# A change to a kernel

A Trainium2 kernel in raw Bass. Each change is traced through the code before it is run; then its result is given, and at the end why.

## The inputs

From the reference program:

~~~python
D_MODEL = 1024
BATCH = 1
SEQ = 512
DEPTH = 1
DEC_BATCH = 8
DEC_SEQ = 4
PAST_LEN = 4096
PAGE_SIZE = 128
S5_WIDTH = D_MODEL // 2
S5_GROUP = 16
S5_GROUPS = S5_WIDTH // S5_GROUP
S5_STATE = 64
MLA_HEADS = 8
QK_NOPE = 64
QK_ROPE = 32
V_DIM = 64
Q_LORA = 384
KV_LORA = 256
ROPE_BASE = 10000.0
Q_BLOCK = 128
D_FF = 2816
NORM_EPS = 1e-6
IN_WIDTH = S5_WIDTH + Q_LORA + KV_LORA + QK_ROPE + 2 * D_MODEL
SPLITS = (S5_WIDTH, S5_WIDTH + Q_LORA, S5_WIDTH + Q_LORA + KV_LORA,
          S5_WIDTH + Q_LORA + KV_LORA + QK_ROPE, S5_WIDTH + Q_LORA + KV_LORA + QK_ROPE + D_MODEL)
kernel_name = "hybrid_s5_mla_macaron_step"
~~~

The reference program's inputs, by name, type and shape:

~~~text
x_prompt: float32 [1, 512, 1024]
x_sample: float32 [8, 4, 1024]
cache_latent: float32 [1, 320, 128, 256]
cache_k_rope: float32 [1, 320, 128, 32]
state_ssm_re: float32 [1, 8, 32, 64]
state_ssm_im: float32 [1, 8, 32, 64]
page_table: int32 [8, 32]
g_ffn1: float32 [1, 1024]
w_ffn1_gate: float32 [1, 1024, 2816]
w_ffn1_up: float32 [1, 1024, 2816]
w_ffn1_down: float32 [1, 2816, 1024]
g_mix: float32 [1, 1024]
w_in: float32 [1, 1024, 3232]
s5_a_re: float32 [1, 32, 64]
s5_a_im: float32 [1, 32, 64]
s5_log_dt: float32 [1, 32]
s5_b_re: float32 [1, 32, 64, 16]
s5_b_im: float32 [1, 32, 64, 16]
s5_c_re: float32 [1, 32, 16, 64]
s5_c_im: float32 [1, 32, 16, 64]
s5_d: float32 [1, 32, 16]
w_glu: float32 [1, 512, 512]
b_glu: float32 [1, 512]
w_a_out: float32 [1, 512, 1024]
g_q: float32 [1, 384]
w_uq: float32 [1, 384, 8, 96]
g_kv: float32 [1, 256]
w_uk: float32 [1, 256, 8, 64]
w_uv: float32 [1, 256, 8, 64]
w_b_out: float32 [1, 512, 1024]
w_out: float32 [1, 1024, 1024]
g_ffn2: float32 [1, 1024]
w_ffn2_gate: float32 [1, 1024, 2816]
w_ffn2_up: float32 [1, 1024, 2816]
w_ffn2_down: float32 [1, 2816, 1024]
g_final: float32 [1024]
~~~

## The kernel

This version passes the check below. Parts that the changes do not touch are left out, as marked.

~~~python
import math
import numpy as np
import concourse.bass as bass
from concourse import mybir
FP = mybir.dt.float32
FR = mybir.dt.float32r
U32 = mybir.dt.uint32
I32 = mybir.dt.int32
ALU = mybir.AluOpType
ACT = mybir.ActivationFunctionType
AX = mybir.AxisListType
P = 128
D_MODEL, SEQ, DEC_BATCH, DEC_SEQ = 1024, 512, 8, 4
NEW = DEC_BATCH * DEC_SEQ
TOK = SEQ + NEW
HALF = TOK // 2
KC = D_MODEL // P
D_FF = 2816
BLOCKS = (12, 10)
S5_WIDTH, S5_GROUP, S5_GROUPS, S5_STATE = 512, 16, 32, 64
UC = S5_WIDTH // P
ST = S5_GROUPS * S5_STATE // P
SEG = 128
NSEG = SEQ // SEG
H, NOPE, ROPE, VD = 8, 64, 32, 64
Q_LORA, KV_LORA = 384, 256
QC, LC = Q_LORA // P, KV_LORA // P
PAGE, N_PAGES = 128, 32
HT = H * DEC_SEQ
GRP = 4
UNIT = 8
UJ = UNIT // GRP
UPB = N_PAGES // UNIT
SCALE = float(np.float32((NOPE + ROPE) ** -0.5))
EPS = 1e-6
MASKED = -1e30
WCH = 12
NRAW = 4
ROUND = 1.5 * 2.0 ** 23
TWO_PI = (6.28125, float(np.float32(2 * math.pi - 6.28125)),
          float(np.float32(2 * math.pi - 6.28125 - float(np.float32(2 * math.pi - 6.28125)))))
PI = 3.1415925
def build(nc, a):
    mem = {}
    base = 16512
    def at(name, shape, dt, offset):
        mem[name] = nc.alloc_sbuf_tensor_at(name, [P] + list(shape), dt, offset=offset)
        return mem[name]
    cursor = [base]
    def new(name, shape, dt=FP):
        off = cursor[0]
        size = 4 * int(np.prod(shape))
        cursor[0] = off + -(-size // 32) * 32
        at(name, shape, dt, off)
        return mem[name]
    def region(size):
        off = cursor[0]
        cursor[0] += size
        return off
    T4 = TOK * 4
    h = new("h", [KC, TOK])
    rstd = new("rstd", [TOK])
    ring_at = cursor[0]
    raw = new("raw", [NRAW, WCH, P])
    w_hi = new("w_hi", [2, WCH, P], FR)
    w_lo = new("w_lo", [2, WCH, P], FR)
    ident = new("ident", [P])
    ones = new("ones", [P])
    causal = new("causal", [P])
# ... lines 70 to 74 left out
    G_KV = 4 * KC
    G_Q = G_KV + LC
    DSKIP = G_Q + QC
    BGLU = DSKIP + UC
    s5p = new("s5p", [24, ST])
    pt_sb = new("pt_sb", [DEC_BATCH * N_PAGES], I32)
    gidx = new("gidx", [DEC_BATCH * UPB * UJ], I32)
    gidx32 = new("gidx32", [DEC_BATCH * UPB * UJ], I32)
    lane = new("lane", [2])
    stat = new("stat", [5, DEC_BATCH * (UPB + 1)])
    carry = new("carry", [4])
    S5_SIZE = ST * SEG * 4 * 2 + 4 * ST * 32 * 4
# ... lines 87 to 97 left out
    x_lo = at("x_lo", [KC, TOK], FR, rx + KC * T4)
    hid_hi = at("hid_hi", [max(BLOCKS), TOK], FR, rh)
    hid_lo = at("hid_lo", [max(BLOCKS), TOK], FR, rh + max(BLOCKS) * T4)
    gate = at("gate", [2, TOK], FP, rt)
    up = at("up", [2, TOK], FP, rt + 2 * T4)
# ... lines 103 to 105 left out
    ssum = at("ssum", [TOK], FP, rt + 2 * T4)
    def inside(name, shape, dt, start, offset, size):
        assert offset + 4 * int(np.prod(shape)) <= size, name
        return at(name, shape, dt, start + offset)
    RX, RH, RT, RF = 2 * KC * T4, 2 * max(BLOCKS) * T4, 8 * T4, 229344 - rf
    q = inside("q", [H, TOK], FP, rx, 0, RX)
# ... lines 112 to 126 left out
    trigq = inside("trigq", [TOK], FP, rt, 7 * T4, RT)
    ktrig = inside("ktrig", [TOK], FP, rf, 0, RF)
    qcos = inside("qcos", [TOK], FP, rf, 0, RF)
    qsin = inside("qsin", [TOK], FP, rt, 4 * T4, RT)
    qlat = inside("qlat", [LC, DEC_BATCH, HT], FP, rf, 4096, RF)
    bw = inside("bw", [2, UC, P], FP, rf, 0, RF)
    s_fwd = inside("s_fwd", [4, SEQ], FP, rx, KC * T4, RX)
    s_in = inside("s_in", [2, SEQ], FP, rx, KC * T4 + 8192, RX)
    s_rot = inside("s_rot", [2, SEQ], FP, rx, KC * T4 + 12288, RX)
    s_bwd = inside("s_bwd", [4, SEQ], FP, rh, 7 * T4, RH)
    s_h = inside("s_h", [2, 2, SEQ], FP, rh, 7 * T4 + 8192, RH)
    n_tmp = inside("n_tmp", [4, ST, DEC_BATCH], FP, rh, 7 * T4 + 16384, RH)
    n_h0 = inside("n_h0", [2, ST, DEC_BATCH], FP, rh, 7 * T4 + 16384 + 2048, RH)
    n_x = inside("n_x", [ST, 2, NEW], FP, rh, 16 * T4, RH)
    n_h = inside("n_h", [ST, 2, NEW], FP, rh, 16 * T4 + 4096, RH)
    y = inside("y", [UC, TOK], FP, rt, 0, RT)
    o_t = inside("o_t", [UC, TOK], FP, rt, 4 * T4, RT)
    RING = (NRAW + 4) * WCH * P * 4
    kv = [inside("kv%d" % x, [UNIT, 512], FP, ring_at, 17408 * x, RING) for x in range(2)]
    kr = [inside("kr%d" % x, [UJ, PAGE], FP, ring_at, 17408 * x + 16384, RING) for x in range(2)]
    small_at = 2 * 17408
    p_n = inside("p_n", [2, UJ * PAGE], FP, ring_at, small_at, RING)
    pt_n = inside("pt_n", [2, UJ * P], FP, ring_at, small_at + 2048, RING)
    v_new = inside("v_new", [KV_LORA], FP, ring_at, small_at + 4096, RING)
    newmask = inside("newmask", [DEC_BATCH * NEW], FP, ring_at, small_at + 5120, RING)
    s_new = inside("s_new", [DEC_BATCH * NEW], FP, ring_at, small_at + 6144, RING)
    p_new = inside("p_new", [DEC_BATCH * NEW], FP, ring_at, small_at + 7168, RING)
    pt_new = inside("pt_new", [DEC_BATCH * HT], FP, ring_at, small_at + 8192, RING)
    qrep = inside("qrep", [DEC_BATCH, HT], FP, ring_at, small_at + 9216, RING)
    o_n = inside("o_n", [DEC_BATCH, KV_LORA], FP, rt, 4 * T4, RT)
    comb = inside("comb", [256], FP, rf, 4608, RF)
    z_hi = inside("z_hi", [UC, TOK], FR, s5_at, 4 * T4, S5_SIZE)
    z_lo = inside("z_lo", [UC, TOK], FR, rh, 16 * T4, RH)
    g_hi = inside("g_hi", [UC, TOK], FR, rh, 0, RH)
    g_lo = inside("g_lo", [UC, TOK], FR, s5_at, 0, S5_SIZE)
    gate_m = inside("gate_m", [2, TOK], FP, rf, 0, RF)
    xb_hi = inside("xb_hi", [KC, TOK], FR, rx, KC * T4, RX)
    xb_lo = inside("xb_lo", [KC, TOK], FR, rh, 8 * T4, RH)
    v_p = inside("v_p", [4, H * VD], FP, s5_at, 4 * T4, S5_SIZE)
# ... lines 166 to 177 left out
    e = nc.alloc_psum_tensor("e", [P, 4, 512], FP)
    d = nc.alloc_psum_tensor("d", [P, 2, 2, 512], FP)
# ... lines 180 to 189 left out
    GU = [2 * n for n in BLOCKS]
    S_MIX = 2 * D_FF // P + 2 * KC
    S_Q = S_MIX + 10
    S_GLU = S_Q + H // 2
    S_A = S_GLU + UC // 2
    S_B = S_A + 3 * KC // 2
    S_OUT = S_B + 3 * KC // 2
    S_FFN2 = S_OUT + KC
    S_END = S_FFN2 + S_MIX
    T_Q = S_MIX + 10
    T_GLU = T_Q + H
    T_V = T_GLU + UC
    T_H = T_V + 4
    T_B = T_H + 3 * H
    T_OUT = T_B + 2 * KC
    T_FFN2 = T_OUT + KC
    def key_tile(hd):
        return T_H + max(0, 3 * hd - 2)
    def branch_tile(hd):
        return T_H + min(3 * hd + 2, 3 * H - 2)
    def last_tile(s):
        if s < S_Q:
            return s
        if s < S_A:
            return T_Q + 2 * (s - S_Q) + 1 if s < S_GLU else T_GLU + 2 * (s - S_GLU) + 1
        if s < S_B:
            i, r = divmod(s - S_A, 3)
            return branch_tile(2 * i) + r if r < 2 else branch_tile(2 * i + 1) + 1
        if s < S_OUT:
            i, r = divmod(s - S_B, 3)
            return T_B + 4 * i + (r if r < 2 else 3)
        return T_OUT + s - S_OUT
    N_FFN1, N_MIX, N_KV, N_Q, N_FFN2, N_FIN = range(6)
    SQ0 = [0, 8, 16, 18, 21, 29]
    SUM0 = [0, 7, 14, 15, 17, 24]
    def slot_chunks(s):
        for first in (0, S_FFN2):
            r = s - first
            if 0 <= r < S_MIX:
                return 8 if r < GU[0] or GU[0] + KC <= r < GU[0] + KC + GU[1] else BLOCKS[r >= GU[0] + KC]
        return 6 if S_Q <= s < S_GLU else 8
    def column(v):
        return (UPB + 1) * (v // UPB) + v % UPB + 1
    def halves(ap):
        return ap.rearrange("p (b n) -> p b n", b=2)
    def dtile(t):
        return d[:, t % 2, :, 0:HALF]
    sem_names = (["raw_in%d" % i for i in range(NRAW)] + ["unit_in0", "unit_in1", "rope_in0", "rope_in1"] +
                 """x_in consts_in s5_in pt_in mixw_in braw_in h0_in mask_in stores
                 hi_done lo_done tile_done evac sq_done sum_done ss_done rms_done rstd_done xhi_done x_ready
                 silu_done hid_done hidh_done hidl_done s5_act s5_dve s5_pool table_done idx_done
                 ktrig_done krot_done krope_done kvn_done cqh_done cq_ready trigq_done qparts q_done
                 qlat_pe qlat_done b_used bk_done kept new_s new_nm new_exp new_t new_pt new_pv new_done skip_done bwt_done bw_done nx_pe nx_done nh_own nh_done
                 x_pe fwd_done in_done scan_own rot_done bwd_done h_done y_pe h_last
                 krope_cp s_pe nm_done exp_done diag_done dve_own t_pe pt_done o_pe o_done
                 un_pe un_sn un_nm un_exp un_t un_pt un_pv un_o vnew_pe vnew_done
                 c_t c_max c_b c_f c_lt c_w c_o c_olat c_u c_ot
                 oh_done o_ready gelu_done zh_done z_ready glu_act zg_done gh_done g_ready
                 gate_done prods merged_done mh_done m_ready y_out nls c_olat_sb c_uv ny_pe ny_done act_own pool_own""".split())
    sem = {n: nc.alloc_semaphore(n) for n in sem_names}
    S = type("Sems", (), sem)
    block = nc.Block()
    block.__enter__()
    @block.sync
    def _(sp):
        def load(dst, src, s):
            sp.dma_start(dst, src).then_inc(s, 16)
        def slot(s, pos, src, n, free=True):
            if free:
                sp.wait_ge(S.lo_done, s - NRAW + 1)
            sp.dma_start(raw[:, pos, 0:n, :], src.rearrange("p (c n) -> p c n", n=P)).then_inc(sem["raw_in%d" % pos], 16)
        def slots(s0, src, count, n, first=0):
            assert s0 % NRAW == 0
            whole = count // NRAW
            if whole:
                with sp.Fori(0, whole) as i:
                    for r in range(NRAW):
                        slot(s0 + r + NRAW * i, r, src[first + r + NRAW * i], n)
            for r in range(whole * NRAW, count):
                slot(s0 + r, r % NRAW, src[first + r], n)
        load(h[:, :, :], a["x"], S.x_in)
        load(gains[:, :], a["gains"], S.consts_in)
        for r in range(NRAW):
            slot(r, r, a["w_gu1"][r], 8, free=False)
        for dst, src in ((ones, "ones"), (ident, "ident"), (causal, "causal"), (ropesum, "ropesum"),
                         (groupsum, "groupsum"), (trig, "trig"), (lane, "lane")):
            load(dst[:, :], a[src], S.consts_in)
# ... lines 277 to 279 left out
        load(b_raw[:, :, :, :], a["b_blk"], S.braw_in)
        load(pt_sb[0:1, :], a["pt_row"], S.pt_in)
        load(gidx[:, :], a["pt_lane"], S.pt_in)
        def ffn_slots(s0, gu, da, db, skip):
            n0 = GU[0] - skip
            slots(s0 + skip, a[gu], n0, 8, first=skip)
            slots(s0 + GU[0], a[da], KC, BLOCKS[0])
            slots(s0 + GU[0] + KC, a[gu], GU[1], 8, first=GU[0])
            slots(s0 + GU[0] + KC + GU[1], a[db], KC, BLOCKS[1])
        ffn_slots(0, "w_gu1", "w_d1a", "w_d1b", NRAW)
        for r in range(4):
            slot(S_MIX + r, r, a["w_in"][r], 8)
        sp.wait_ge(S.tile_done, S_MIX)
        load(w_ukt[0:NOPE, :, :], a["w_ukt"], S.mixw_in)
        load(w_uk[:, :, :], a["w_uk"], S.mixw_in)
        load(w_uv[:, :, :], a["w_uv"], S.mixw_in)
        for r in range(4, 10):
            slot(S_MIX + r, r % NRAW, a["w_in"][r], 8)
        for r in range(H // 2):
            slot(S_Q + r, (S_Q + r) % NRAW, a["w_q"][r], 6)
        sp.wait_ge(S.tile_done, T_GLU)
        load(newmask[0:HT, :], a["newmask"], S.mask_in)
        load(n_h0[:, :, :, :], a["h0"], S.h0_in)
        for v in range(DEC_BATCH * UPB):
            if v >= 2:
                sp.wait_ge(S.un_pv, v - 1)
            for g in range(UNIT):
                page = sp.value_load(pt_sb[0:1, v * UNIT + g:v * UNIT + g + 1], min_val=0, max_val=a["kv_src"].shape[0] - 1)
                load(kv[v % 2][:, g, :], a["kv_src"][bass.ds(page, 1)].rearrange("a p n -> p (a n)"), sem["unit_in%d" % (v % 2)])
            if v == 2:
                sp.wait_ge(S.kvn_done, LC)
                load(a["ckv_out"], ckv[:, :, :], S.kept)
                load(a["krope_out"], krope[0:ROPE, :], S.kept)
        sp.wait_ge(S.nh_done, 1)
        load(a["ssm_s"], n_last[:, :, :, :], S.nls)
        sp.wait_ge(S.un_pv, DEC_BATCH * UPB)
        for s in range(S_GLU, S_FFN2):
            slot(s, s % NRAW, a["w_post"][s - S_GLU], 8)
            if s == S_A:
                sp.wait_ge(S.h_done, ST)
                load(a["ssm_p"], s5p[:, 22:24, :], S.stores)
        ffn_slots(S_FFN2, "w_gu2", "w_d2a", "w_d2b", 0)
        for m in range(KC):
            sp.wait_ge(S.y_out, m + 1)
            load(a["y_out"][:, m, :], h[:, m, :], S.stores)
        sp.wait_ge(S.stores, 16 * (1 + KC))
    @block.scalar
    def _(act):
        own = [0]
        def link(ins):
            own[0] += 1
            ins.then_inc(S.act_own, 1)
            act.wait_ge(S.act_own, own[0])
        def split_hi(s, tiles, i=0, n=None):
            if s >= S_END:
                return
            n = slot_chunks(s) if n is None else n
            act.wait_ge(sem["raw_in%d" % (s % NRAW)], 16 * (s // NRAW + 1) + 16 * i)
            if tiles is not None:
                act.wait_ge(S.tile_done, tiles)
            nc.scalar.copy(w_hi[:, s % 2, 0:n, :], raw[:, s % NRAW, 0:n, :]).then_inc(S.hi_done, 1)
        def split_next(s):
            split_hi(s, last_tile(s - 2) + 1)
        def square(norm, k, src):
            if k >= 2:
                act.wait_ge(S.sum_done, SUM0[norm] + max(1, k - 2))
            nc.scalar.activation(m_sq[:, k % 2, :], src, ACT.Square).then_inc(S.sq_done, 1)
        def scaled_hi(dst, src, g):
            nc.scalar.activation(dst, src, ACT.Copy, scale=gains[:, g:g + 1]).then_inc(S.xhi_done, 1)
        def root(norm, bank, width):
            act.wait_ge(S.ss_done, norm + 1)
            nc.scalar.activation(halves(rms[:, :]), e[:, bank:bank + 2, 0:HALF], ACT.Sqrt,
                                 bias=lane[:, 1:2], scale=1.0 / width).then_inc(S.rms_done, 1)
        def ffn(s0, t0, f0, norm, g_next, norm_next):
            s, t, f = s0, t0, f0
            for b, nb in enumerate(BLOCKS):
                def gate_up(i, last=False):
                    for r in range(4):
                        n = nb if last and r >= 2 else 8
                        split_hi(s + r + 2, t + r + 1 + 4 * i, i, n)
                        if b == 0 and r == 0 and isinstance(i, int) and i == 0:
# ... lines 361 to 365 left out
                        else:
                            act.wait_ge(S.hid_done, f + j + 1 + 2 * i)
                            nc.scalar.copy(hid_hi[:, 2 * i + j, :], hid[:, j, :]).then_inc(S.hidh_done, 1)
                gate_up(0)
                if nb // 2 > 2:
                    with act.Fori(1, nb // 2 - 1) as i:
                        gate_up(i)
                gate_up(nb // 2 - 1, last=True)
                s, t, f = s + 2 * nb, t + 2 * nb, f + nb
                if s0 == 0 and b == 0:
                    s5_parameters()
# ... lines 377 to 384 left out
        def s5_parameters():
            act.wait_ge(S.s5_in, 48)
            nc.scalar.activation(s5p[:, DT, :], s5p[:, LDT, :], ACT.Exp).then_inc(S.s5_act, 1)
            act.wait_ge(S.s5_dve, 1)
            nc.scalar.activation(s5p[:, MAG, :], s5p[:, TA, :], ACT.Exp).then_inc(S.s5_act, 1)
            act.wait_ge(S.s5_dve, 2)
            nc.scalar.activation(s5p[:, SINT, :], s5p[:, TH, :], ACT.Sin)
            nc.scalar.activation(s5p[:, SHALF, :], s5p[:, TH, :], ACT.Sin, scale=0.5).then_inc(S.s5_act, 1)
            nc.scalar.mul(cim[:, :, :], cim[:, :, :], -1.0)
# ... lines 394 to 426 left out
        for v in range(DEC_BATCH * UPB):
# ... lines 428 to 435 left out
            if v >= 2:
                act.wait_ge(S.un_pv, v - 1)
            nc.scalar.copy(pt_n[:, v % 2, :], e[:, 2, 0:UJ * P]).then_inc(S.un_pt, 1)
        split_next(S_GLU)
        split_next(S_GLU + 1)
# ... lines 441 to 448 left out
        def glu_product(i):
            act.wait_ge(S.zg_done, i + 1)
            nc.scalar.activation(g_hi[:, i, :], y[:, i, :], ACT.Copy, scale=0.5).then_inc(S.gh_done, 1)
# ... lines 452 to 461 left out
        def turned(n):
            act.wait_ge(S.t_pe, n + 1)
            if n >= 2:
                act.wait_ge(S.o_pe, n - 1)
            w = (n % 4 + 1) * P
            nc.scalar.copy(pt_p[:, n % 2, 0:w], e[:, 2, 0:w]).then_inc(S.pt_done, 1)
        def gates(t, count):
            for x in range(2):
                act.wait_ge(S.evac, t + x + 1)
                nc.scalar.activation(gate_m[:, x, :], gate_m[:, x, :], ACT.Tanh, scale=0.5).then_inc(S.gate_done, 1)
# ... lines 472 to 494 left out
        def merged_hi(m):
            act.wait_ge(S.merged_done, m + 1)
            nc.scalar.activation(m_hi[:, m, :], merged[:, m % 2, :], ACT.Copy, scale=0.5).then_inc(S.mh_done, 1)
# ... lines 498 to 516 left out
    def _(pool):
        own = [0]
        def link(ins):
            own[0] += 1
            ins.then_inc(S.pool_own, 1)
            pool.wait_ge(S.pool_own, own[0])
        def add_squares(norm, n):
            for k in range(1, n):
                pool.wait_ge(S.sq_done, SQ0[norm] + k + 1)
                if k >= 2:
                    pool.wait_ge(S.sum_done, SUM0[norm] + k - 1)
                nc.gpsimd.tensor_tensor(m_sum[:, :], m_sq[:, 0, :] if k == 1 else m_sum[:, :],
                                        m_sq[:, k % 2, :], ALU.add).then_inc(S.sum_done, 1)
        def ffn(t0, f0, norm_next):
            t, f = t0, f0
            for b, nb in enumerate(BLOCKS):
                with pool.Fori(0, nb // 2) as i:
                    for j in range(2):
                        pool.wait_ge(S.silu_done, f + j + 1 + 2 * i)
                        pool.wait_ge(S.evac, t + 2 * j + 2 + 4 * i)
                        nc.gpsimd.tensor_tensor(hid[:, j, :], silu[:, j, :], up[:, j, :], ALU.mult).then_inc(S.hid_done, 1)
                        pool.wait_ge(S.hidh_done, f + j + 1 + 2 * i)
                        nc.gpsimd.tensor_tensor(hid_lo[:, 2 * i + j, :], hid[:, j, :],
                                                hid_hi[:, 2 * i + j, :].bitcast(FP), ALU.subtract).then_inc(S.hidl_done, 1)
                t, f = t + 2 * nb + KC, f + nb
                if t0 == 0 and b == 0:
                    phase_table()
                if b == 1:
                    add_squares(norm_next, KC)
        def phase_table():
            pool.wait_ge(S.s5_dve, 3)
            pool.wait_ge(S.hidl_done, BLOCKS[0])
            nc.gpsimd.memset(tcos[:, :, 0:1], 1.0)
            nc.gpsimd.memset(tsin[:, :, 0:1], 0.0)
# ... lines 551 to 553 left out
            while 1 << m < SEG:
# ... lines 555 to 568 left out
                m += 1
            pool.wait_ge(S.braw_in, 16)
            pool.wait_ge(S.s5_dve, 4)
            kre, kim = (s5p[:, x, :].rearrange("p (j o) -> p j o", o=1).to_broadcast([P, ST, 32]) for x in (KRE, KIM))
            nc.gpsimd.tensor_tensor(b_tmp[:, 0], b_raw[:, 0], kre, ALU.mult)
# ... lines 574 to 582 left out
        ffn(0, 0, N_MIX)
        pool.wait_ge(S.evac, S_MIX + 1)
        nc.gpsimd.tensor_tensor(ktrig[:, :], kraw[:, :], trig[:, :], ALU.mult).then_inc(S.ktrig_done, 1)
        add_squares(N_KV, LC)
        add_squares(N_Q, QC)
        for hd in range(H):
            pool.wait_ge(S.evac, T_Q + hd + 1)
            nc.gpsimd.tensor_tensor(q[NOPE:NOPE + ROPE, hd, :], qcos[NOPE:NOPE + ROPE, :], qsin[NOPE:NOPE + ROPE, :],
                                    ALU.add).then_inc(S.q_done, 1)
        pool.wait_ge(S.q_done, H)
        def sum_in(j):
            pool.wait_ge(S.fwd_done, j + 1)
            if j >= 1:
                pool.wait_ge(S.rot_done, j)
            nc.gpsimd.tensor_tensor(s_in[:, 0, :], s_fwd[:, 0, :], s_fwd[:, 1, :], ALU.add)
            nc.gpsimd.tensor_tensor(s_in[:, 1, :], s_fwd[:, 2, :], s_fwd[:, 3, :], ALU.subtract).then_inc(S.in_done, 1)
        def sum_out(j):
            pool.wait_ge(S.bwd_done, j + 1)
            if j >= 2:
                pool.wait_ge(S.y_pe, j - 1)
            nc.gpsimd.tensor_tensor(s_h[:, j % 2, 0, :], s_bwd[:, 0, :], s_bwd[:, 1, :], ALU.subtract)
            link(nc.gpsimd.tensor_tensor(s_h[:, j % 2, 1, :], s_bwd[:, 2, :], s_bwd[:, 3, :], ALU.add))
            nc.gpsimd.tensor_copy(s5p[:, 22:24, j], s_h[:, j % 2, :, SEQ - 1]).then_inc(S.h_done, 1)
        def gather(v):
            if v >= 2:
                pool.wait_ge(S.un_pe, v - 1)
            for j in range(UJ):
                n = v * UJ + j
                nc.gpsimd.indirect_dma_start(kr[v % 2][:, j, :], None, a["kr_src"],
                                             bass.IndirectOffsetOnAxis(ap=gidx32[:, n:n + 1].bitcast(U32), axis=0)
                                             ).then_inc(sem["rope_in%d" % (v % 2)], 16)
        def sample_step(t):
            ar, ai = (s5p[:, x, :].rearrange("p (j o) -> p j o", o=1).to_broadcast([P, ST, DEC_BATCH]) for x in (ABR, ABI))
            now = [n_h[:, :, x, t::DEC_SEQ] for x in range(2)]
            xin = [n_x[:, :, x, t::DEC_SEQ] for x in range(2)]
            old = [n_h0[:, x] if t == 0 else n_h[:, :, x, t - 1::DEC_SEQ] for x in range(2)]
            nc.gpsimd.tensor_tensor(n_tmp[:, 0], old[0], ar, ALU.mult)
            nc.gpsimd.tensor_tensor(n_tmp[:, 1], old[1], ai, ALU.mult)
            nc.gpsimd.tensor_tensor(n_tmp[:, 2], old[1], ar, ALU.mult)
            link(nc.gpsimd.tensor_tensor(n_tmp[:, 3], old[0], ai, ALU.mult))
            nc.gpsimd.tensor_tensor(n_tmp[:, 0], n_tmp[:, 0], n_tmp[:, 1], ALU.subtract)
            link(nc.gpsimd.tensor_tensor(n_tmp[:, 2], n_tmp[:, 2], n_tmp[:, 3], ALU.add))
            nc.gpsimd.tensor_tensor(now[0], n_tmp[:, 0], xin[0], ALU.add)
            link(nc.gpsimd.tensor_tensor(now[1], n_tmp[:, 2], xin[1], ALU.add))
        pool.wait_ge(S.idx_done, 1)
        pool.wait_ge(S.tile_done, T_GLU)
        gather(0)
        gather(1)
        sum_in(0)
        pool.wait_ge(S.nx_done, 1)
        pool.wait_ge(S.h0_in, 16)
        for j in range(ST):
            if 2 * j + 2 < DEC_BATCH * UPB:
                gather(2 * j + 2)
            if j + 1 < ST:
                sum_in(j + 1)
            if 2 * j + 3 < DEC_BATCH * UPB:
                gather(2 * j + 3)
            sum_out(j)
            if j % 3 == 0 and 0 < j <= 3 * DEC_SEQ:
                sample_step(j // 3 - 1)
            if j == 3 * DEC_SEQ:
                nc.gpsimd.tensor_copy(n_last[:, 0], n_h[:, :, 0, DEC_SEQ - 1::DEC_SEQ])
                nc.gpsimd.tensor_copy(n_last[:, 1], n_h[:, :, 1, DEC_SEQ - 1::DEC_SEQ]).then_inc(S.nh_done, 1)
        pool.wait_ge(S.ny_pe, 1)
        pool.wait_ge(S.h_done, ST)
        for x in range(2):
            ins = nc.gpsimd.tensor_copy(k_h[NOPE:NOPE + ROPE, x, :], krope[NOPE:NOPE + ROPE, 0:SEQ])
        ins.then_inc(S.krope_cp, 1)
        pool.wait_ge(S.krope_cp, 1)
        for m in range(KC):
            pool.wait_ge(S.evac, T_B + 4 * (m // 2) + 2 + m % 2 + 1)
            if m >= 2:
                pool.wait_ge(S.m_ready, m - 1)
            nc.gpsimd.tensor_tensor(merged[:, m % 2, :], a_branch[:, m, :], b_branch[:, m % 2, :], ALU.add).then_inc(S.merged_done, 1)
        add_squares(N_FFN2, KC)
        ffn(T_FFN2, D_FF // P, N_FIN)
    @block.vector
    def _(dve):
        own = [0]
        def link(ins):
            own[0] += 1
            ins.then_inc(S.dve_own, 1)
            dve.wait_ge(S.dve_own, own[0])
        def split_lo(s, i=0, n=None):
            if s >= S_END:
                return
            n = slot_chunks(s) if n is None else n
            dve.wait_ge(S.hi_done, s + 1 + 4 * i)
            nc.vector.tensor_tensor(w_lo[:, s % 2, 0:n, :], raw[:, s % NRAW, 0:n, :],
                                    w_hi[:, s % 2, 0:n, :].bitcast(FP), ALU.subtract).then_inc(S.lo_done, 1)
        def scaled_lo(dst, src, g, hi, done, value, inc):
            dve.wait_ge(done, value)
            nc.vector.scalar_tensor_tensor(out=dst, in0=src, scalar=gains[:, g:g + 1], in1=hi.bitcast(FP),
                                           op0=ALU.mult, op1=ALU.subtract).then_inc(inc, 1)
        def inverse(norm, dst, link_it=True):
            dve.wait_ge(S.rms_done, norm + 1)
            ins = nc.vector.reciprocal(dst[:, :], rms[:, :])
            if link_it:
                link(ins)
        def scale_out(t, dst, by, lo=0, hi=P):
            dve.wait_ge(S.tile_done, t + 1)
            nc.vector.tensor_tensor(halves(dst), d[lo:hi, t % 2, :, 0:HALF], halves(by[lo:hi, :]), ALU.mult).then_inc(S.evac, 1)
        def ffn(s0, t0, f0, norm, g_next, x_count):
            s, t = s0, t0
            for b, nb in enumerate(BLOCKS):
                def gate_up(i, last=False):
                    for r in range(4):
                        split_lo(s + r + 2, i, nb if last and r >= 2 else 8)
                        if b == 0 and r == 0 and isinstance(i, int) and i == 0:
                            inverse(norm, rstd)
                        dst = (gate, up)[r % 2][:, r // 2, :]
                        dve.wait_ge(S.tile_done, t + r + 1 + 4 * i)
                        nc.vector.tensor_tensor(halves(dst), d[:, r % 2, :, 0:HALF], halves(rstd[:, :]), ALU.mult).then_inc(S.evac, 1)
                if s0 == 0 and b == 1:
                    dve.wait_ge(S.table_done, 1)
                gate_up(0)
                if nb // 2 > 2:
                    with dve.Fori(1, nb // 2 - 1) as i:
                        gate_up(i)
                gate_up(nb // 2 - 1, last=True)
                s, t = s + 2 * nb, t + 2 * nb
                if s0 == 0 and b == 0:
                    s5_parameters()
# ... lines 707 to 714 left out
        def s5_parameters():
            def p(x):
                return s5p[:, x, :]
            def tt(o, x, y_, op):
                link(nc.vector.tensor_tensor(p(o), p(x), p(y_), op))
# ... lines 720 to 793 left out
        for c in range(LC):
            nc.vector.tensor_copy(qlat[:, c].rearrange("p b (h t) -> p h b t", h=H),
                                  e[:, 0, c * 256:(c + 1) * 256].rearrange("p (h b t) -> p h b t", h=H, b=DEC_BATCH))
        nc.vector.tensor_copy(qrep[:, :, :], e[:, 1, 0:256].rearrange("p (b n) -> p b n", b=DEC_BATCH)).then_inc(S.qlat_done, 1)
        dve.wait_ge(S.pt_in, 32)
        nc.vector.tensor_scalar(gidx32[:, :], gidx[:, :], float(ROPE), lane[:, 0:1], ALU.mult, ALU.add).then_inc(S.idx_done, 1)
# ... lines 800 to 824 left out
        def seg(ap):
            return ap.rearrange("p (s n) -> p s n", s=NSEG)
        def phases(j):
            c = tcos[:, j:j + 1, :].to_broadcast([P, NSEG, SEG])
            s = tsin[:, j:j + 1, :].to_broadcast([P, NSEG, SEG])
            return c, s
        def forward(j):
            dve.wait_ge(S.x_pe, j + 1)
            if j >= 1:
                dve.wait_ge(S.in_done, j)
            c, s = phases(j)
            xr, xi = seg(x_s[:, 0, :]), seg(x_s[:, 1, :])
            nc.vector.tensor_tensor(seg(s_fwd[:, 0, :]), xr, c, ALU.mult)
            nc.vector.tensor_tensor(seg(s_fwd[:, 1, :]), xi, s, ALU.mult)
            nc.vector.tensor_tensor(seg(s_fwd[:, 2, :]), xi, c, ALU.mult)
            nc.vector.tensor_tensor(seg(s_fwd[:, 3, :]), xr, s, ALU.mult).then_inc(S.fwd_done, 1)
# ... lines 841 to 860 left out
        def backward(j):
            if j >= 1:
                dve.wait_ge(S.h_done, j)
            c, s = phases(j)
            sr, si = seg(s_rot[:, 0, :]), seg(s_rot[:, 1, :])
            nc.vector.tensor_tensor(seg(s_bwd[:, 0, :]), sr, c, ALU.mult)
            nc.vector.tensor_tensor(seg(s_bwd[:, 1, :]), si, s, ALU.mult)
            nc.vector.tensor_tensor(seg(s_bwd[:, 2, :]), sr, s, ALU.mult)
            nc.vector.tensor_tensor(seg(s_bwd[:, 3, :]), si, c, ALU.mult).then_inc(S.bwd_done, 1)
        def add_skip(c):
            dve.wait_ge(S.y_pe, 4 * c + 4)
            nc.vector.scalar_tensor_tensor(out=y[:, c, 0:SEQ], in0=u[:, c, 0:SEQ], scalar=gains[:, DSKIP + c:DSKIP + c + 1],
                                           in1=y_s, op0=ALU.mult, op1=ALU.add).then_inc(S.skip_done, 1)
        def unit_max(v):
            c = column(v)
            one, before = slice(c, c + 1), slice(c - 1, c)
            dve.wait_ge(S.un_pe, v + 1)
            link(nc.vector.tensor_reduce(stat[:, 2, one], e[:, v % 2, 0:UJ * PAGE], AX.X, ALU.max, negate=True))
            link(nc.vector.tensor_tensor(stat[:, 0, one], stat[:, 2, one], stat[:, 0, before], ALU.min))
            nc.vector.tensor_tensor(stat[:, 2, one], stat[:, 0, one], stat[:, 0, before], ALU.subtract).then_inc(S.un_nm, 1)
        def unit_add(v):
            c, b = column(v), v // UPB
            one, before = slice(c, c + 1), slice(c - 1, c)
            dve.wait_ge(S.un_pv, v + 1)
            nc.vector.scalar_tensor_tensor(out=stat[:, 4, one], in0=stat[:, 4, before], scalar=stat[:, 3, one],
                                           in1=stat[:, 1, one], op0=ALU.mult, op1=ALU.add)
            nc.vector.scalar_tensor_tensor(out=o_n[:, b, :], in0=o_n[:, b, :], scalar=stat[:, 3, one],
                                           in1=e[:, 3, 0:KV_LORA], op0=ALU.mult, op1=ALU.add).then_inc(S.un_o, 1)
# ... lines 889 to 929 left out
        def glu_product(i):
            dve.wait_ge(S.glu_act, i + 1)
            nc.vector.scalar_tensor_tensor(out=y[:, i, :], in0=gate_m[:, i % 2, :], scalar=1.0, in1=y[:, i, :],
                                           op0=ALU.add, op1=ALU.mult).then_inc(S.zg_done, 1)
            dve.wait_ge(S.gh_done, i + 1)
            nc.vector.scalar_tensor_tensor(out=g_lo[:, i, :], in0=y[:, i, :], scalar=0.5, in1=g_hi[:, i, :].bitcast(FP),
                                           op0=ALU.mult, op1=ALU.subtract).then_inc(S.g_ready, 1)
# ... lines 937 to 957 left out
        def keys(hd):
            t = key_tile(hd)
            dve.wait_ge(S.tile_done, t + 1)
            nc.vector.tensor_copy(k_h[0:NOPE, hd % 2, :], d[0:NOPE, t % 2, 0, :]).then_inc(S.evac, 1)
        def inverse_sum(n):
            dve.wait_ge(S.exp_done, n + 1)
            link(nc.vector.reciprocal(stat[:, 2, n:n + 1], stat[:, 1, n:n + 1]))
            if n >= 2:
                dve.wait_ge(S.t_pe, n - 1)
            nc.vector.tensor_scalar(diag[:, n % 2, :], ident[:, :], stat[:, 2, n:n + 1], None, ALU.mult).then_inc(S.diag_done, 1)
        def attended(hd):
            dve.wait_ge(S.o_pe, 4 * hd + 4)
            lo = VD * (hd % 2)
            nc.vector.tensor_copy(o_t[lo:lo + VD, hd // 2, 0:SEQ], e[lo:lo + VD, 3, :]).then_inc(S.o_done, 1)
        def branch(t, hd, x, dst):
            if hd % 2 == 0:
                scale_out(t + x, gate_m[:, x, :], rstd)
            else:
                dve.wait_ge(S.gate_done, hd + x)
                dve.wait_ge(S.tile_done, t + x + 1)
                nc.vector.scalar_tensor_tensor(out=halves(dst), in0=halves(gate_m[:, x, :]), scalar=1.0, in1=dtile(t + x),
                                               op0=ALU.add, op1=ALU.mult).then_inc(S.evac, 1)
# ... lines 980 to 1008 left out
        def merged_lo(m):
            dve.wait_ge(S.mh_done, m + 1)
            nc.vector.scalar_tensor_tensor(out=m_lo[:, m, :], in0=merged[:, m % 2, :], scalar=0.5, in1=m_hi[:, m, :].bitcast(FP),
                                           op0=ALU.mult, op1=ALU.subtract).then_inc(S.m_ready, 1)
# ... lines 1013 to 1038 left out
    def _(pe):
        mm = nc.tensor.matmul
        def products(par, pos, c0, nk, xh, xl, m=P, wait_x=None, value=0, columns=(0, 1)):
            for k in range(nk):
                if wait_x is not None:
                    pe.wait_ge(wait_x, value + k + 1)
                for w, x in ((w_hi, xh), (w_hi, xl), (w_lo, xh)):
                    for b in columns:
                        first = k == 0 and x is xh and w is w_hi
                        stop = k == nk - 1 and w is w_lo
                        ins = mm(d[0:m, par, b, 0:HALF], w[:, pos, c0 + k, 0:m], x[:, k, b * HALF:(b + 1) * HALF], start=first, stop=stop)
            return ins
        def tile(s, t, pos, c0, nk, xh, xl, i_s=0, i_t=0, free=True, **kw):
            pe.wait_ge(S.lo_done, s + 1 + i_s)
            if free:
                pe.wait_ge(S.evac, t - 1 + i_t)
            products(t % 2, pos, c0, nk, xh, xl, **kw).then_inc(S.tile_done, 1)
        def column_sums(norm, bank, before=None):
            if before is not None:
                pe.wait_ge(*before)
            pe.wait_ge(S.sum_done, SUM0[norm + 1] if norm < N_FIN else SUM0[N_FIN] + KC - 1)
            for b in range(2):
                ins = mm(e[:, bank + b, 0:HALF], ones[:, :], m_sum[:, b * HALF:(b + 1) * HALF], start=True, stop=True)
            ins.then_inc(S.ss_done, 1)
        def ffn(s0, t0, f0, norm, x_count, before):
            s, t, f = s0, t0, f0
            for b, nb in enumerate(BLOCKS):
                wx = dict(wait_x=S.x_ready, value=x_count) if b == 0 else {}
                tile(s, t, 0, 0, KC, x_hi, x_lo, free=t > 0, **wx)
                if b == 0:
                    column_sums(norm, 0, before)
                tile(s + 1, t + 1, 1, 0, KC, x_hi, x_lo)
                with pe.Fori(1, nb) as i:
                    for r in range(2):
                        tile(s + r, t + r, r, 0, KC, x_hi, x_lo, i_s=2 * i, i_t=2 * i)
                s, t, f = s + 2 * nb, t + 2 * nb, f + nb
                pe.wait_ge(S.hidl_done, f)
                with pe.Fori(0, KC // 2) as i:
                    for r in range(2):
                        tile(s + r, t + r, r, 0, nb, hid_hi, hid_lo, i_s=2 * i, i_t=2 * i)
                s, t = s + KC, t + KC
        pe.wait_ge(S.consts_in, 128)
        ffn(0, 0, 0, N_FFN1, 0, None)
        t = S_MIX
        for i in range(10):
            wx = dict(wait_x=S.x_ready, value=KC) if i == 0 else {}
            tile(t + i, t + i, i % 2, 0, KC, x_hi, x_lo, **wx)
            if i == 0:
                column_sums(N_MIX, 0, (S.rms_done, N_FFN1 + 1))
            if i == 4:
                pe.wait_ge(S.ktrig_done, 1)
                pe.wait_ge(S.rms_done, N_MIX + 1)
                for b in range(2):
                    ins = mm(e[:, b, 0:HALF], ropesum[0:2 * ROPE, :], ktrig[0:2 * ROPE, b * HALF:(b + 1) * HALF], start=True, stop=True)
                ins.then_inc(S.krot_done, 1)
                column_sums(N_KV, 2)
            if i == 8:
                column_sums(N_Q, 2, (S.rms_done, N_KV + 1))
        for hd in range(H):
            wx = dict(wait_x=S.cq_ready, value=0) if hd == 0 else {}
            tile(S_Q + hd // 2, T_Q + hd, (S_Q + hd // 2) % 2, 3 * (hd % 2), QC, cq_hi, cq_lo, **wx)
        pe.wait_ge(S.mixw_in, 48)
        pe.wait_ge(S.evac, T_Q + H)
# ... lines 1102 to 1110 left out
        for x in range(2):
            for j in range(ST):
                lo = 32 * (j % 4)
                ins = mm(e[lo:lo + 32, 2 + x, (j // 4) * P:(j // 4 + 1) * P], kb[:, x, j, :], ident[:, :], start=True, stop=True)
        ins.then_inc(S.bwt_done, 1)
        pe.wait_ge(S.qlat_done, 1)
        for b in range(DEC_BATCH):
            o = e[0:HT, 0, b * NEW:(b + 1) * NEW]
            for c in range(LC):
                mm(o, qlat[:, c, b, :], ckv[:, c, SEQ:TOK], start=c == 0, stop=False)
            ins = mm(o, qrep[0:ROPE, b, :], krope[0:ROPE, SEQ:TOK], start=False, stop=True)
        ins.then_inc(S.new_s, 1)
        pe.wait_ge(S.bw_done, 1)
        for c in range(LC):
            ins = mm(e[0:NEW, 3, c * P:(c + 1) * P], ckv[:, c, SEQ:TOK], ident[:, :], start=True, stop=True)
        ins.then_inc(S.vnew_pe, 1)
        for j in range(ST):
# ... lines 1128 to 1133 left out
        for b in range(DEC_BATCH):
            ins = mm(e[0:NEW, 2, b * HT:(b + 1) * HT], p_new[0:HT, b * NEW:(b + 1) * NEW], ident[0:HT, 0:HT], start=True, stop=True)
        ins.then_inc(S.new_t, 1)
        pe.wait_ge(S.vnew_done, 1)
# ... lines 1138 to 1141 left out
        ins.then_inc(S.new_pv, 1)
        def state_inputs(j):
            if j >= 1:
                pe.wait_ge(S.fwd_done, j)
            lo, c = 32 * (j % 4), j // 4
            for x in range(2):
                ins = mm(x_s[:, x, :], bw[lo:lo + 32, x, c, :], u[lo:lo + 32, c, 0:SEQ], start=True, stop=True)
            ins.then_inc(S.x_pe, 1)
        def outputs(j):
            lo = 32 * (j % 4)
            if j % 4 == 0 and j:
                pe.wait_ge(S.skip_done, j // 4)
            pe.wait_ge(S.h_done, j + 1)
            mm(y_s[lo:lo + 32, :], cre[:, j, :], s_h[:, j % 2, 0, :], start=True, stop=False)
            mm(y_s[lo:lo + 32, :], cim[:, j, :], s_h[:, j % 2, 1, :], start=False, stop=True).then_inc(S.y_pe, 1)
        def unit_scores(v):
            b, x = v // UPB, v % 2
            pe.wait_ge(sem["unit_in%d" % x], 16 * UNIT * (v // 2 + 1))
            pe.wait_ge(sem["rope_in%d" % x], 16 * UJ * (v // 2 + 1))
            if v >= 2:
                pe.wait_ge(S.un_exp, v - 1)
            for c in range(LC):
                for g in range(GRP):
                    mm(e[32 * g:32 * g + 32, x, 0:UJ * PAGE], qlat[:, c, b, :], kv[x][:, g::GRP, c * PAGE:(c + 1) * PAGE],
                       start=c == 0, stop=False)
            for g in range(GRP):
                ins = mm(e[32 * g:32 * g + 32, x, 0:UJ * PAGE], qrep[32 * g:32 * g + 32, b, :], kr[x][32 * g:32 * g + 32, :, :],
                         start=False, stop=True)
            ins.then_inc(S.un_pe, 1)
        def unit_turn(v):
            pe.wait_ge(S.un_exp, v + 1)
            if v >= 1:
                pe.wait_ge(S.un_pt, v)
            for j in range(UJ):
                ins = mm(e[:, 2, j * P:(j + 1) * P], p_n[:, v % 2, j * P:(j + 1) * P], ident[:, :], start=True, stop=True)
            ins.then_inc(S.un_t, 1)
        def unit_values(v):
            pe.wait_ge(S.un_pt, v + 1)
            if v >= 1:
                pe.wait_ge(S.un_o, v)
            for j in range(UJ):
                for g in range(GRP):
                    ins = mm(e[32 * g:32 * g + 32, 3, 0:KV_LORA], pt_n[:, v % 2, j * P + 32 * g:j * P + 32 * g + 32],
                             kv[v % 2][:, GRP * j + g, 2 * PAGE:2 * PAGE + KV_LORA], start=j == 0, stop=j == UJ - 1)
            ins.then_inc(S.un_pv, 1)
        pe.wait_ge(S.nx_done, 1)
        state_inputs(0)
        pe.wait_ge(S.new_done, 1)
        for v in range(DEC_BATCH * UPB):
            j = v // 2
            unit_scores(v)
            if v % 2 == 0 and j + 1 < ST:
                state_inputs(j + 1)
            if v % 2 == 1 and j >= 1:
                outputs(j - 1)
            unit_turn(v)
            unit_values(v)
        pe.wait_ge(S.nh_done, 1)
        for j in range(ST):
            lo = 32 * (j % 4)
            o = y_n[lo:lo + 32, (j // 4) * NEW:(j // 4 + 1) * NEW]
            mm(o, cre[:, j, :], n_h[:, j, 0, :], start=True, stop=False)
            ins = mm(o, cim[:, j, :], n_h[:, j, 1, :], start=False, stop=True)
        outputs(ST - 1)
        pe.wait_ge(S.y_pe, ST)
        pe.nop().then_inc(S.ny_pe, 1)
        def glu(i):
            s = S_GLU + i // 2
            tile(s, T_GLU + i, s % 2, 4 * (i % 2), UC, z_hi, z_lo)
        pe.wait_ge(S.c_max, 1)
        mm(e[0:8, 0, 0:P], s5p[:, NR, 0:8], ident[:, :], start=True, stop=True).then_inc(S.c_t, 1)
        pe.wait_ge(S.c_b, 1)
        mm(e[:, 1, 0:8], comb[0:8, 128:256], ident[0:8, 0:8], start=True, stop=True).then_inc(S.c_lt, 1)
        pe.wait_ge(S.c_w, 1)
        mm(e[:, 2, 0:8], groupsum[:, :], s5p[:, TB, 8:16], start=True, stop=True).then_inc(S.c_u, 1)
        pe.wait_ge(S.z_ready, UC)
# ... lines 1218 to 1239 left out
        def keys(hd):
            t = key_tile(hd)
            pe.wait_ge(S.evac, t - 1)
            for c in range(LC):
                ins = mm(d[0:NOPE, t % 2, 0, :], w_uk[:, c, hd * NOPE:(hd + 1) * NOPE], ckv[:, c, 0:SEQ],
                         start=c == 0, stop=c == LC - 1)
            ins.then_inc(S.tile_done, 1)
        def scores(n):
            hd, i = n // 4, n % 4
            if i == 0:
                pe.wait_ge(S.evac, key_tile(hd) + 1)
            if n >= 2:
                pe.wait_ge(S.exp_done, n - 1)
            mm(e[:, n % 2, 0:(i + 1) * P], q[0:NOPE + ROPE, hd, i * P:(i + 1) * P], k_h[0:NOPE + ROPE, hd % 2, 0:(i + 1) * P],
               start=True, stop=False)
            mm(e[:, n % 2, i * P:(i + 1) * P], ident[:, :], causal[:, :], start=False, stop=True).then_inc(S.s_pe, 1)
        def turn(n):
            pe.wait_ge(S.diag_done, n + 1)
            if n >= 1:
                pe.wait_ge(S.pt_done, n)
            for k in range(n % 4 + 1):
                ins = mm(e[:, 2, k * P:(k + 1) * P], p_p[:, n % 2, k * P:(k + 1) * P], diag[:, n % 2, :], start=True, stop=True)
            ins.then_inc(S.t_pe, 1)
        def values(n):
            hd, i = n // 4, n % 4
            lo = VD * (hd % 2)
            pe.wait_ge(S.pt_done, n + 1)
            if i == 0 and hd >= 2:
                pe.wait_ge(S.o_done, hd - 1)
            for k in range(i + 1):
                ins = mm(e[lo:lo + VD, 3, i * P:(i + 1) * P], v_p[:, k, hd * VD:(hd + 1) * VD], pt_p[:, n % 2, k * P:(k + 1) * P],
                         start=k == 0, stop=k == i)
            ins.then_inc(S.o_pe, 1)
        def branch(hd, i):
# ... lines 1274 to 1281 left out
            if hd % 2 == 0:
                ins = products(t % 2, s % 2, 0, KC, xb_hi, xb_lo, columns=(b,))
            else:
                ins = products(t % 2, s % 2, UC * x, UC, g_hi, g_lo, columns=(b,))
            if b == 1:
                ins.then_inc(S.tile_done, 1)
# ... lines 1288 to 1304 left out
        for i in range(KC // 2):
            s, t = S_B + 3 * i, T_B + 4 * i
            tile(s, t, s % 2, 0, KC, xb_hi, xb_lo)
            tile(s + 1, t + 1, (s + 1) % 2, 0, KC, xb_hi, xb_lo)
            if i == 0:
# ... lines 1310 to 1319 left out
def chunks(w):
    k, m = w.shape
    return w.reshape(k // 128, 128, m // 128, 128).transpose(2, 1, 0, 3).reshape(m // 128, 128, k)
def columns(v):
    return v.reshape(-1, 128).T
def laid_out(i):
# ... lines 1326 to 1350 left out
    def branch(gate, w):
        return np.concatenate([chunks(gate).reshape(KC // 2, 2, P, 1024), pair(chunks(w)).reshape(KC // 2, 1, P, 1024)], 1).reshape(-1, P, 1024)
# ... lines 1353 to 1363 left out
    def block_diagonal(v):
        o = np.zeros((2, S5_STATE, ST, 2, S5_GROUP), f32)
        for g in range(2):
            o[g, :, :, g, :] = v[g::2].transpose(1, 0, 2)
        return o.reshape(P, ST, 2 * S5_GROUP)
# ... lines 1369 to 1379 left out
    pos = np.concatenate([np.arange(SEQ), np.tile(PAST_LEN + np.arange(DEC_SEQ), DEC_BATCH)]).astype(f32)
# ... lines 1381 to 1387 left out
    out["ropesum"] = np.tile(np.eye(ROPE, dtype=f32), (P // ROPE, P // ROPE))
    out["groupsum"] = np.tile(np.eye(HT, dtype=f32), (GRP, GRP))
# ... lines 1390 to 1395 left out
PAST_LEN, ROPE_BASE = 4096, 10000.0
_OUTS = {"y_out": (P, KC, TOK), "ckv_out": (P, LC, TOK), "krope_out": (ROPE, TOK), "ssm_p": (P, 2, ST), "ssm_s": (P, 2, ST, DEC_BATCH)}
def kernel(**inputs):
# ... lines 1399 to 1402 left out
    a = {k: nc.dram_tensor(k, v.shape, mybir.dt.from_np(v.dtype), kind="ExternalInput").ap() for k, v in arrays.items()}
    for k, shape in _OUTS.items():
        a[k] = nc.dram_tensor(k, shape, FP, kind="ExternalOutput").ap()
# ... lines 1406 to 1408 left out
    y, ckv, kr = tokens(r["y_out"]), tokens(r["ckv_out"]), r["krope_out"].T
# ... lines 1410 to 1417 left out
~~~

## The check

Each version is built for the chip and then run in the instruction-level simulator with its race detector on. The run must end, and the outputs must be finite and agree with the reference within bounds. A version can fail by a data race, a semaphore race, a deadlock, NaN or inf, wrong values, a read of memory that it has not written, or a refusal by the build. The simulator fills memory that was never written with NaN and refuses most reads of bytes that still belong to an earlier tile.

## Change 1, to the kernel above

~~~diff
--- before.py
+++ after.py
@@ -1168,6 +1168,9 @@
                 ins = mm(e[32 * g:32 * g + 32, x, 0:UJ * PAGE], qrep[32 * g:32 * g + 32, b, :], kr[x][32 * g:32 * g + 32, :, :],
                          start=False, stop=True)
             ins.then_inc(S.un_pe, 1)
+        def keep_warm(columns):
+            if columns:
+                mm(d[:, 1, 1, 512 - columns:512], ident[:, :], q[:, 0, 0:columns], start=True, stop=True)
         def unit_turn(v):
             pe.wait_ge(S.un_exp, v + 1)
             if v >= 1:
@@ -1190,12 +1193,15 @@
         for v in range(DEC_BATCH * UPB):
             j = v // 2
             unit_scores(v)
+            keep_warm(384)
             if v % 2 == 0 and j + 1 < ST:
                 state_inputs(j + 1)
             if v % 2 == 1 and j >= 1:
                 outputs(j - 1)
             unit_turn(v)
+            keep_warm(256)
             unit_values(v)
+            keep_warm(256)
         pe.wait_ge(S.nh_done, 1)
         for j in range(ST):
             lo = 32 * (j % 4)
~~~

### Trace

1. The diff, hunk by hunk.
 - Hunk 1 adds `keep_warm(columns)`: one matmul into `d[:, 1, 1, 512 - columns:512]`, stationary `ident`, moving `q[:, 0, 0:columns]`, with start and stop set. It has no wait and no increment.
 - Hunk 2 calls it three times per unit: 384 columns after `unit_scores(v)`, 256 after `unit_turn(v)`, 256 after `unit_values(v)`. With `DEC_BATCH * UPB` = 8*4 = 32 units, that is 96 extra matmuls. No semaphore is touched.

2. Legality. `ident` is [128,128] FP, and the moving operand is [128,384] or [128,256] FP, with K = 128 on both. The output is 128 partitions by at most 384 fp32, bytes 512 to 2047 of one 2 KiB bank. `q` is [8, 544], so columns 0:384 of head 0 are inside its row. The Trainium skill on PSUM limits one matmul to one bank of 512 fp32, and this obeys it.

3. Does anything else live in bank d[1][1] during the unit loop? `e` has four banks, all used by units: scores in `e[.., x, ..]` (0 and 1), turn in 2, values in 3. That leaves d's four banks for `x_s` (two times 512 columns), `y_s` (512 columns) and `y_n`. `y_n` needs UC*NEW = 4*32 = 128 columns. The lines defining these views are left out. Three banks are full with `x_s` and `y_s`, so one bank remains for `y_n`; the largest call starts at column 512-384 = 128, just past a 128-column `y_n` at the bank's start. The printed sizes fit d[1][1] being that bank, but the placement itself is not shown.

4. Can `start=True` spoil an accumulation? The flag clears bits over the whole bank on all four quadrants, not data. `y_n` is written only after `pe.wait_ge(S.nh_done, 1)`, after the last `keep_warm` of v=31, with its own start=True and stop=True pairs. Matmuls complete in program order. The groups open across instructions in `unit_scores` and `unit_values` are in e, and each `outputs` pair closes before the next `keep_warm`. No group spans a call in that bank.

5. Is an earlier reader of d[1][1] still active at v=0? The Q tiles end at T_Q+H = T_GLU, and PE does `pe.wait_ge(S.evac, T_Q + H)`, so those evacuations finished. The n_x products in the partly omitted lines are followed by `pe.wait_ge(S.nx_done, 1)` before `state_inputs(0)`. `pe.wait_ge(S.new_done, 1)` follows. During the loop DVE's `forward` reads `x_s` and `add_skip` reads `y_s`, other banks under step 3. After the loop, GLU tiles in d come later on PE, and `y_n` readers sit behind `ny_pe`.

6. Who wrote `q[:, 0, 0:384]`? Rows 64:96 come from Pool: `q[NOPE:NOPE + ROPE, hd, :]`, incrementing `q_done`. Rows 0:64 belong to the DVE evacuation behind `evac`. The qlat/qrep chain needs all of this; its PE wait is left out, but `pe.wait_ge(S.qlat_done, 1)` depends on it. Independently, Pool runs `pool.wait_ge(S.q_done, H)` before any `sum_in`, and no later than `outputs`; for v=0 the qrep chain is what orders it, since `qrep` carries the rope part.

7. Are rows 96:128 ever written? The printed `scores` uses only `q[0:NOPE + ROPE]`, 96 rows, so those rows may be unwritten as `q`. `q` sits at rx offset 0. `x_lo` is at `rx + KC * T4`, which leaves the first KC*T4 bytes to `x_hi`, a [8, 544] tensor scaled through `gains[:, g:g + 1]` on all 128 partitions. Head 0 then overlays chunk 0 exactly. The stale rows hold finite scaled activations, ordered for PE by `x_ready` in the mixer tiles. This is a raw address overlay, not a pool tile. A stale value reaches only rows 96:127 of a scratch output that nothing reads.

8. Does anyone overwrite `q` while the extra reads run? `s_fwd`, `s_in`, `s_rot` start at rx + KC*T4, past `q`. Prefill `scores` reads `q` later on the same PE queue, so rows 0:96 must survive until then, and later reuse is ordered behind that read.

9. Waits and counts. `ins.then_inc(S.un_pe, 1)`, `un_t` and `un_pv` stay on their own matmuls. At v=0, 1, 16 and 31 each threshold keeps its value. No call waits, so no cycle can be added.

10. Weighing. The riskiest new access is the full-partition read of `q` rows 96:128, closed by `x_hi` having filled those bytes, with the bank placement next, closed by the column counts and `nx_done`. Scratch results are never consumed. The forecast is that the version passes; the residual risk lies in the omitted view and layout lines.

Verdict before the run: it passes the check (chance of passing: 83 in 100).

### Result

The version read memory that it had not written, or went out of bounds.

~~~text
RuntimeError: Attempt to read data for sbuf tensor q_83 (id: 40) accessed memory that's potentially conflicting with
  - x_hi_73 (line 47, 
~~~

## Trying a fix

The message refuses a read through q_83 (id 40) of bytes that still conflict with x_hi_73; the text is cut after "(line 47, ", a line attached to x_hi. The change's `mm(d[:, 1, 1, 512 - columns:512], ident[:, :], q[:, 0, 0:columns], ...)` reads all 128 partitions of `q`. A head has NOPE + ROPE = 64 + 32 = 96 rows, and `scores` reads only `q[0:NOPE + ROPE, ...]`, so rows 96:128 likely still belong to `x_hi`, which step 7 places beneath `q`. Step 7 excused those rows as finite, yet the check refuses most reads of bytes of an earlier tile whatever their value. A repair can read only rows written as `q`; `ident` must then shrink to the same 96 contraction rows. All three calls share this line, and the other printed matmul reads of `q` stay within 96 rows.

~~~diff
--- before.py
+++ after.py
@@ -1171,5 +1171,5 @@
         def keep_warm(columns):
             if columns:
-                mm(d[:, 1, 1, 512 - columns:512], ident[:, :], q[:, 0, 0:columns], start=True, stop=True)
+                mm(d[:, 1, 1, 512 - columns:512], ident[0:NOPE + ROPE, :], q[0:NOPE + ROPE, 0, 0:columns], start=True, stop=True)
         def unit_turn(v):
             pe.wait_ge(S.un_exp, v + 1)
~~~

Both operands now have 96 partitions, the row count `scores` already uses, and the output keeps 128 partitions. Pool issues `gather(0)` after `pool.wait_ge(S.q_done, H)`, and `unit_scores(0)` waits on `rope_in0`, so rows 64:96 are ready before the first call; rows 0:64 are likely covered by the wait on `evac`. No count or space changes. The remaining risk is the unprinted placement of `y_n`, which a second fault could involve; a pass is likely. Chance of passing: 88 in 100.

The patched version passed the check.

The run confirms that 96 rows of `q` and of `ident` suffice; the patched version was not run on a chip. The patch cures the fault, since rows 96 to 127 are no longer read. It gives up those 32 contraction rows and keeps all three calls. That `evac` covers rows 0 to 63 was a guess at left-out lines, marked likely, and no other printed place needs mending.

## Why change 1 failed

The rule is the check's own: most reads are refused where the bytes still belong to an earlier tensor. An address overlay does not hand them over; a write under the new name does. Before the change, the slice `q[0:NOPE + ROPE, ...]` kept the printed matmul reads off the stale rows. Only the checker objects, as far as the printed code shows, since no printed line uses the product.

The trace in hindsight. Step 7 found the right rows and the right neighbour, then closed on the wrong rule. It said "The stale rows hold finite scaled activations" and "This is a raw address overlay, not a pool tile", assuming that old valid data under another name may be read. Its own facts, a 128-row read against 96 rows in `scores`, should have ended in a forecast of a refused read.

Step 10 repeated the error by offering `x_hi` having filled the bytes as the closing fact. It also ranked an unread result as safety, which speaks to the numbers and not to whether the read is allowed.

Step 6 assigned rows 0 to 63 to a Vector evacuation whose lines are not printed. The bank placement left open in step 3 is kept by the patched version, which still writes `d[:, 1, 1, 512 - columns:512]` and passes.

To carry over. When a new instruction reads an existing buffer, compare the partitions and columns it reads with those written under that same name. In this simulator, most reads of bytes left by an overlaid tensor are refused when they are made through a tensor that has not written them, even if the bytes are finite and the result is never read.
